# A change to a kernel

A Trainium2 kernel in raw Bass. Each change is traced through the code before it is run; then its result is given, and at the end why.

## The inputs

From the reference program:

~~~python
D_MODEL = 1024
BATCH = 1
SEQ = 512
DEPTH = 2
DEC_BATCH = 8
DEC_SEQ = 8
PAST_LEN = 256
PAGE_SIZE = 128
SSD_HEADS = 6
SSD_HEAD_DIM = 64
SSD_INNER = SSD_HEADS * SSD_HEAD_DIM
SSD_GROUPS = 2
SSD_STATE = 128
SSD_CONV = 4
SSD_CONV_DIM = SSD_INNER + 2 * SSD_GROUPS * SSD_STATE
SSD_CHUNK = 64
GLA_HEADS = 4
GLA_HEAD_K = 32
GLA_HEAD_V = 64
GLA_DK = GLA_HEADS * GLA_HEAD_K
GLA_DV = GLA_HEADS * GLA_HEAD_V
GLA_GATE_RANK = 16
GLA_TAU = 16.0
GLA_CHUNK = 16
ATT_HEADS = 6
ATT_HEAD_DIM = 64
ATT_DIM = ATT_HEADS * ATT_HEAD_DIM
DILATION_PATTERNS = ((128, 1), (512, 4), (2048, 16))
ATT_MAX_WINDOW = 2048
ATT_KEYS = DILATION_PATTERNS[0][0] // DILATION_PATTERNS[0][1] + 1
ATT_Q_BLOCK = 64
D_MIX = SSD_INNER + GLA_DV + ATT_DIM
IN_SPLITS = (SSD_INNER, SSD_CONV_DIM, SSD_HEADS,
             GLA_DK, GLA_DK, GLA_DV, GLA_DV, GLA_GATE_RANK,
             ATT_DIM, ATT_DIM, ATT_DIM)
D_IN_PROJ = sum(IN_SPLITS)
D_FF = ((8 * D_MODEL // 3 + 127) // 128) * 128
~~~

The reference program's inputs, by name, type and shape:

~~~text
x_prompt: float32 [1, 512, 1024]
x_sample: float32 [8, 8, 1024]
c_prompt: float32 [1, 1024]
c_sample: float32 [8, 1024]
state_ssd: float32 [2, 8, 6, 64, 128]
state_ssd_conv: float32 [2, 8, 3, 896]
state_gla: float32 [2, 8, 4, 32, 64]
cache_attn_k: float32 [2, 8, 256, 6, 64]
cache_attn_v: float32 [2, 8, 256, 6, 64]
w_in: float32 [2, 1024, 3222]
w_out: float32 [2, 1024, 1024]
ssd_conv_w: float32 [2, 4, 896]
ssd_conv_b: float32 [2, 896]
ssd_dt_bias: float32 [2, 6]
ssd_a_log: float32 [2, 6]
ssd_d: float32 [2, 6]
ssd_norm_w: float32 [2, 384]
gla_w_gate: float32 [2, 16, 128]
gla_b_gate: float32 [2, 128]
gla_norm_w: float32 [2, 64]
norm_w: float32 [2, 3, 1024]
w_mod: float32 [2, 1024, 9216]
b_mod: float32 [2, 9216]
ffn1_w_in: float32 [2, 1024, 5632]
ffn1_w_out: float32 [2, 2816, 1024]
ffn2_w_in: float32 [2, 1024, 5632]
ffn2_w_out: float32 [2, 2816, 1024]
norm_f: float32 [1024]
~~~

## The kernel

This version passes the check below. Parts that the changes do not touch are left out, as marked.

~~~python
import math
from contextlib import ExitStack
import concourse.bass as bass
from concourse import mybir
F32 = mybir.dt.float32
F32R = mybir.dt.float32r
I32 = mybir.dt.int32
ALU = mybir.AluOpType
ACT = mybir.ActivationFunctionType
AX = mybir.AxisListType
D = 1024
DEPTH = 2
SEQ = 512
# ... lines 14 to 17 left out
P = 128
# ... lines 19 to 32 left out
AH, AD = 6, 64
AI = AH * AD
NJ = AH * AD // P
NCH = SEQ // P
NTT = NCH + 1
# ... lines 38 to 48 left out
IN_UNITS = [("gqk", O_GQ, 256), ("lr", O_LR, 128), ("gv", O_GV, 256),
            ("aqk", O_AQ, 256), ("aqk", O_AQ + 256, 256), ("aqk", O_AQ + 512, 256),
            ("av", O_AV, 192), ("av", O_AV + 192, 192),
# ... lines 52 to 64 left out
def projection_groups():
    out = []
    for u, (kind, c0, width) in enumerate(IN_UNITS):
        nth = sum(1 for k, _, _ in IN_UNITS[:u] if k == kind)
        if kind in ("av", "gv"):
# ... lines 70 to 88 left out
def program(nc, A, O):
    ctx = ExitStack()
    with ctx:
# ... lines 92 to 98 left out
        def sem(name):
            if name not in stage_sems:
                stage_sems[name] = stage_ctx.enter_context(nc.semaphore(name))
            return stage_sems[name]
        retired = []
        def end_stage():
            for scope, _ in retired:
                scope.close()
            retired[:] = [(stage_ctx.pop_all(), list(stage_sems.values()))]
# ... lines 108 to 130 left out
        PS = ctx.enter_context(nc.psum_tensor("PS", [P, 8, 512], F32))
# ... lines 132 to 198 left out
        def unit_kind(n):
# ... lines 200 to 205 left out
            half, r = divmod(m, HF + DT)
# ... lines 207 to 339 left out
        def next_hi(e, unit):
            n, high, _ = unit
            e.wait_ge(w_ready[n % 2], 32 * (n // 2 + 1))
            e.activation(high, wslot[:, n % 2, 0:high.shape[-1]], ACT.Copy).then_inc(w_hi, 1)
        def next_lo(e, unit):
            n, high, low = unit
# ... lines 346 to 610 left out
        def prompt(h):
            return slice(h * HALF, min(SEQ, (h + 1) * HALF))
# ... lines 613 to 641 left out
        def tail_dve(e, q, m, banks, first_done, second_done, opening, before=lambda: None):
# ... lines 643 to 674 left out
        def ffn_block(l, q, k, m_gate, n0, next_units, pending):
# ... lines 676 to 678 left out
            if True:
# ... lines 680 to 757 left out
                with nc.Block(no_gpsimd_drain=True) as block:
# ... lines 759 to 946 left out
                    def _(e):
# ... lines 948 to 971 left out
                        def unit(half, n, i, opening=False, middle=None, ending=None):
                            g = tile_of(half, n, i)
                            u, s = g - PLAIN, unit_set(half, n)
                            if not opening:
                                gate_b(half, n - 1, i)
                            e.wait_ge(s_ready, 4 * u + 4)
                            hi_rest(n, i)
                            copy(g, 1, s1, s, 1)
                            if not opening or half == 0:
                                high_act(g - 1, g - 1 - half * HF)
                            if middle is None:
                                hi_gate(n + 1, i, lambda: e.wait_ge(prod, 6 * u + 2))
                            copy(g, 2, s2, s, 3)
                            if middle:
                                middle()
                            copy(g, 3, s7, s + 1, 4)
                            if middle is None:
                                e.wait_ge(s_ready, 4 * u + 7)
                                hi_sums()
                            e.wait_ge(comb, 3 * u + 1)
                            e.activation(s1, s1, ACT.Silu).then_inc(gate_ready, 1)
# ... lines 993 to 1061 left out
                        for half in range(2):
# ... lines 1063 to 1065 left out
                            unit(half, a, 0, opening=True)
                            if half == 0 and early:
                                keep_rows(-2)
                            pairs(e, a + 1, b - 1, lambda n, i: unit(half, n, i))
                            unit(half, b - 1, 0, middle=lambda: down_hi(e, b))
# ... lines 1071 to 1095 left out
                    def _(e):
# ... lines 1097 to 1153 left out
                        def unit(half, n, i, opening=False, middle=None):
                            g = tile_of(half, n, i)
                            u, s = g - PLAIN, unit_set(half, n)
                            if not opening:
                                second_half(g - 1)
                            if middle is None:
                                weight_sums(half, n + 1, i)
                            lo_rest(n, i, groups_of(g, 2))
                            if not opening or half == 0:
                                low_act(g - 1, g - 1 - half * HF)
                            if middle is None:
                                lo_gate(n + 1, i, groups_of(g + 1, 1))
                                last_sum(half, n + 1, i)
                            combine(s1, s + 2, 1, g, 2, 1)
                            if middle:
                                middle()
                            combine(s7, s, 2, g, 5, 3)
                            if middle is None:
                                lo_sums(groups_of(g + 1, 2))
                            combine(s2, s + 1, 3, g, 6, 2)
                            first_half(g)
# ... lines 1175 to 1277 left out
                        for half in range(2):
# ... lines 1279 to 1281 left out
                            unit(half, a, 0, opening=True)
                            pairs(e, a + 1, b - 1, lambda n, i: unit(half, n, i))
                            unit(half, b - 1, 0, middle=lambda: down_lo(e, b))
# ... lines 1285 to 1332 left out
        for l in range(DEPTH):
# ... lines 1334 to 1354 left out
            att_in = gla_in.enter_context(ExitStack())
            akT, av = scoped(att_in, "att_in", [(NJ, T), (NTT, AI)])
            gla_in2 = gla_in.enter_context(ExitStack())
            glr, gv = scoped(gla_in2, "gla_in", [(1, T), (NTT, GDV)])
            gqT, gkT, glr = gqk[:, 0, :], gqk[:, 1, :], glr[:, 0, :]
            oT = gqk
            q = "mx_"
            groups = GROUPS
            NG = len(groups)
            NU_IN = len(IN_UNITS)
            on_act = [g[1] in ("gr", "zx") or n % 2 == 0 for n, g in enumerate(groups)]
            kept_by = [sem("proj_kept_act") if a else sem("proj_kept_dve") for a in on_act]
            kept_no = [sum(1 for m in range(n + 1) if on_act[m] == on_act[n]) for n in range(NG)]
            last_group = [max(n for n, g in enumerate(groups) if g[0] == u) for u in range(NU_IN)]
            scope = ExitStack()
            hH, hL = [own(scope, q + n, [P, DT * T + P - TS], F32R) for n in ("hH", "hL")]
            own(scope, q + "weights", [P, 4 * SLOT])
            wH, wL = in_w
            att_t = own(scope, "att_prompt", [P, 2 * SEQ + 2 * SEQ + 2 * NCH * P])
            Sn, Pr, PT = carve(att_t, [(2, SEQ), (2, SEQ), (2, NCH, P)])
            tmp_t = own(scope, q + "tmp", [P, 2 * T])
            (tmp,), ts = carve(tmp_t, [(2, T)]), Sn[:, 0, :]
            pending = (2, 5)
            def bank_of(n):
                return 4 if n == 2 else 2 * (n % 2)
            def ring(d, h):
                m = (DT * h + d) % 4
                return tmp_t[:, m * HALF:m * HALF + prompt(h).stop - prompt(h).start]
            def tile_of_h(x, d, h):
                return x[:, d * T + prompt(h).start:d * T + prompt(h).stop]
            def samples_of_h(x):
                return x[:, 0:DT * T].rearrange("p (d t) -> p d t", t=T)[:, :, SEQ:T]
# ... lines 1387 to 1392 stand in the diff
            G, eG, kE, S0, St, Ws = carve(U_t, [(1, T), (1, T), (1, T), (NB, GDV), (2, GDV), (GH, TS)])
            X, qx, qE = carve(att_t, [(2, T), (2, T), (1, T)])
            kx = tmp
            (kEm,) = carve(att_t, [(NB, P)])
            masked = qx[:, 0, 0:GDV]
            cv = tmp
            oroot = [rms[:], tmp[:, 0, :]]
            cin_rows = gv.rearrange("p c v -> p (c v)")[:, 0:CT * P]
            G, ga, gb, eG, qE, kE, wg = [v[:, 0, :] for v in (G, eG, kE, eG, qE, kE, wg)]
            LEVELS = [None, 0, 1, 6, 5, 4, 3, 2]
            NLEV = len(LEVELS)
            HC = P // 2
            LEV_QK = [0] + [1 + 2 * n for n in range(NLEV - 1)]
            def lev_width(n):
                return T if n == 0 or LEVELS[n] <= 2 else SEQ
            def first(v, k):
                return v.rearrange("p (b t) -> p b t", t=2 ** (k + 1))[:, :, 0:2 ** k]
            def second(v, k):
                return v.rearrange("p (b t) -> p b t", t=2 ** (k + 1))[:, :, 2 ** k:2 ** (k + 1)]
            def lev_columns(n, v):
                return first(v, 0) if n == 0 else second(v, LEVELS[n])
            group_of = {k: min(n for n, g in enumerate(groups) if g[1] == k) for k in ("gqk", "lr", "gv", "aqk", "gr")}
            GATE_AT = group_of["gv"]
            LEV_AT = group_of["aqk"] - 1
            STATE_AT = LEV_AT + NLEV + 1
            group_of_tile = {g[4] - NJ: n for n, g in enumerate(groups) if g[1] == "zx"}
            ATT_FROM = last_group[max(u for u, x in enumerate(IN_UNITS) if x[0] in ("aqk", "av"))] + 1
            CONV_ORDER = [g[4] - NJ for g in groups if g[1] == "zx" and g[4] >= NJ]
            CIN_AT = 6
            def conv_of(s):
                i, odd = divmod(s - CIN_AT - 2, 2)
                return i if not odd and 0 <= i < CT else None
            SILU_AT = {19: CONV_ORDER[:3], 21: CONV_ORDER[3:6], 23: CONV_ORDER[6:]}
            DENSE_LAG = 2
            NS = NU + 3
            def group_at(s):
                n, part = divmod(s - DENSE_LAG, 2)
                return (ATT_FROM + n, part) if n >= 0 and ATT_FROM + n < NG else (None, 0)
            with nc.Block(no_gpsimd_drain=True) as block:
                @block.sync
                def _(e):
# ... lines 1434 to 1441 left out
                    for n in range(u_in + 2, u_out + 2):
                        if n == u_in + 4:
                            clear_retired(e)
                        if n == u_in + 11:
# ... lines 1446 to 1455 left out
                            for t in range(NTT):
# ... lines 1457 to 1462 left out
                                e.dma_start(dst, av[0:P if t < NCH else TS, t, :]).then_inc(sem("v_stored"), 16)
# ... lines 1464 to 1477 left out
                def _(e):
# ... lines 1479 to 1512 left out
                    def level(n):
# ... lines 1514 to 1524 left out
                        for c in range(NCH):
                            for h in range(GH):
                                r = slice(h * GK, (h + 1) * GK)
# ... lines 1528 to 1530 left out
                        if lev_width(n) == T:
                            for h in range(GH):
                                r = slice(h * GK, (h + 1) * GK)
# ... lines 1534 to 1546 left out
                    def gla_chunk(c):
# ... lines 1548 to 1556 left out
                        for p2 in range(2):
                            e.matmul(PS[:, 4 + p2, c * P:(c + 1) * P], St[:, c % 2, p2 * P:(p2 + 1) * P],
                                     qE[:, c * P:(c + 1) * P], start=True, stop=False, skip_group_check=True)
                            for h2 in range(2):
                                h = 2 * p2 + h2
                                ins = intra(PS[h2 * GV:(h2 + 1) * GV, 4 + p2, c * P:(c + 1) * P], slice(0, P), c,
                                            W[:, h, c * P:(c + 1) * P], h)
                        ins.then_inc(sem("gla_o"), 1)
                    def gla_sample_out():
                        e.wait_ge(sem("s0_loaded"), 16 * GH)
                        e.wait_ge(sem("gla_masked"), NCH)
                        for p2 in range(2):
                            for b in range(NB):
                                e.matmul(PS[:, 6, p2 * TS + b * NI:p2 * TS + (b + 1) * NI], S0[:, b, p2 * P:(p2 + 1) * P],
                                         qE[:, SEQ + b * NI:SEQ + (b + 1) * NI], start=(p2 == 0 and b == 0), stop=False,
                                         skip_group_check=True)
                        for h in range(GH):
                            p2, h2 = divmod(h, 2)
                            ins = intra(PS[h2 * GV:(h2 + 1) * GV, 6, p2 * TS:(p2 + 1) * TS], slice(0, TS), NCH,
                                        Ws[0:TS, h, :], h)
                        ins.then_inc(sem("gla_o"), 1)
                    def gla_norm_sums():
                        for p2 in range(2):
                            e.wait_ge(sem("o_squares"), p2 + 1)
                            e.wait_ge(sem("masks_loaded"), 16)
                            for h in range(2):
                                ins = e.matmul(PS[:, 4 + 2 * p2 + h, 0:HALF], bd64[:], halves(oroot[p2])[:, h, :],
                                               start=True, stop=True)
                            ins.then_inc(sem("o_sumsq"), 1)
                    def turn_cin():
                        e.wait_ge(sem("cin_loaded"), 16)
                        for c in range(CT):
                            ins = e.transpose(PS[:, 7, c * NC3:(c + 1) * NC3], cin_rows[0:NC3, c * P:(c + 1) * P],
                                              ident[0:NC3, 0:NC3])
                        ins.then_inc(sem("cin_turned"), 1)
                        e.wait_ge(sem("cin_kept"), 1)
                    def gla_sample_state():
                        e.wait_ge(sem("kEm_ready"), 1)
                        e.wait_ge(sem("o_root"), 2)
                        for b in range(NB):
                            ins = e.matmul(PS[:, 4 + b // 2, (b % 2) * GDV:(b % 2 + 1) * GDV], kEm[0:TS, b, :],
# ... lines 1598 to 1611 stand in the diff
                        for s in range(i + 1):
# ... lines 1613 to 1629 stand in the diff
                            e.wait_ge(sem(q + "h_ready"), lows(kt, h))
                            for c in range(2):
                                ins = products(e, [PS[:, bank_of(c) + h, 0:HALF]], [x[:, kt, c * P:(c + 1) * P] for x in w],
                                               [x_parts(hH, hL, kt)[h]], kt == 0, kt == DT - 1)
                                if h == 1 and kt == DT - 1:
                                    ins.then_inc(group_done, 1)
                    def third_group(h):
                        w = [slot_view(x, u_in + 1).rearrange("p (k n) -> p k n", k=DT) for x in (wH, wL)]
                        for kt in range(DT):
                            ins = products(e, [PS[:, bank_of(2) + h, 0:HALF]], [x[:, kt, :] for x in w],
                                           [x_parts(hH, hL, kt)[h]], kt == 0, kt == DT - 1)
                        return ins
                    e.wait_ge(w_split, u_in + 1)
                    first_groups(0)
                    second_sums(e, q)
                    e.wait_ge(w_split, u_in + 2)
                    third_group(0)
                    first_groups(1)
                    third_group(1).then_inc(group_done, 1)
                    e.wait_ge(sem("pads_ready"), 2)
                    for n in range(ATT_FROM):
                        if n >= 3:
                            group(n)
                        if n == GATE_AT:
                            gate_in()
                        if 0 <= n - LEV_AT < NLEV:
                            level(n - LEV_AT)
                        if n == STATE_AT:
                            turn_ke()
                        if 0 <= n - STATE_AT - 1 < NCH:
                            gla_chunk(n - STATE_AT - 1)
                        if n == STATE_AT + 1 + NCH:
                            gla_sample_out()
                        if n == STATE_AT + 2 + NCH:
                            gla_norm_sums()
                        if n == ATT_FROM - 1:
                            gla_sample_state()
                    for s in range(NS):
                        n, part = group_at(s)
                        if n is not None:
                            group(n, part, 2)
                        if s == 0:
# ... lines 1672 to 1683 stand in the diff
                    e.wait_ge(group_done, groups_after(u_in - 1) + n + 1)
                    def move(dst, src, f=None, scale=1.0):
                        if on_scalar:
                            return e.activation(dst, src, ACT.Copy if f is None else f, scale=scale)
                        if scale != 1.0:
                            return e.tensor_scalar(dst, src, scale, None, ALU.mult)
                        return e.tensor_copy(dst, src)
                    nt = P if c < NCH else TS
                    if kind == "aqk":
                        ins = move(halves((aqT if m < NJ else akT)[:, m % NJ, :]), bank2(b))
                    elif kind == "gqk":
                        if m == 0:
                            ins = move(halves(gqT), bank2(b), scale=GK ** -0.5)
                        else:
                            ins = move(halves(gkT), bank2(b))
                    elif kind == "lr":
                        move(halves(glr[0:RANK, :]), PS[0:RANK, b:b + 2, 0:HALF])
                        ins = move(halves(glr[DT_AT:DT_AT + SH, :]), PS[DT_AT:DT_AT + SH, b:b + 2, 0:HALF])
                    elif kind == "gr":
                        ins = move(halves(grT[:, m, :]), bank2(b), ACT.Silu)
                    elif kind in ("av", "gv"):
                        width = IN_UNITS[u][2]
                        dst = av[0:nt, c, m * width:(m + 1) * width] if kind == "av" else gv[0:nt, c, :]
                        ins = move(dst, PS[0:nt, b, 0:width])
                    elif m < 3:
                        ins = move(halves(zT[:, m, :]), bank2(b), ACT.Silu)
                    else:
                        t = m - 3
                        e.wait_ge(sem("gla_stored"), 16 * 2 * GH)
                        move(U[:, t, CONV - 1:CONV - 1 + HALF], PS[:, b, 0:HALF])
                        move(U[:, t, CONV - 1 + HALF:CONV - 1 + SEQ], PS[:, b + 1, 0:SEQ - HALF])
                        ins = move(Us[:, t, :, CONV - 1:],
                                   PS[:, b + 1, SEQ - HALF:HALF].rearrange("p (b i) -> p b i", i=NI))
                    ins.then_inc(kept_by[n], 1)
                @block.scalar
                def _(e):
                    def high(d, h):
                        e.wait_ge(sem(q + "t_ready"), DT * h + d + 1)
                        e.activation(tile_of_h(hH, d, h), ring(d, h), ACT.Identity, bias=mod_col(3, d))\
                            .then_inc(sem(q + "h_hi"), 1)
                    for d in range(DT):
                        high(d, 0)
                    second_root(e, q)
                    high(0, 1)
                    e.wait_ge(sem(q + "h_sample"), 1)
                    e.activation(samples_of_h(hH), ts.rearrange("p (d t) -> p d t", d=DT), ACT.Copy)\
                        .then_inc(sem(q + "h_hi_samples"), 1)
# ... lines 1731 to 1744 stand in the diff
                            .then_inc(sem("o_kept"), 1)
                    def lev_exp(n):
                        w = lev_width(n)
                        e.wait_ge(sem("lev_dist"), n)
                        e.activation(X[:, n % 2, 0:w], X[:, n % 2, 0:w], ACT.Exp).then_inc(sem("lev_exp"), 1)
                    def after_group(n):
                        if on_act[n]:
                            keep(e, n, True)
                        if n in last_group and groups[n][0] + 2 < NU_IN:
                            split_hi(e, wH, u_in + groups[n][0] + 2)
                    for n in range(ATT_FROM):
                        after_group(n)
                        if n == GATE_AT:
                            e.wait_ge(sem("gate_abs"), 1)
                            e.activation(ga, ga, ACT.Exp, scale=-1.0).then_inc(sem("gate_exp"), 1)
                            e.wait_ge(sem("dt_kept"), 4)
                            e.activation(dt_abs, dt_abs, ACT.Exp, scale=-1.0).then_inc(sem("dt_exp"), 1)
                            e.wait_ge(sem("ssd_params"), 16 * 3)
                            e.activation(alog6, alog6, ACT.Exp).then_inc(sem("dt_ln"), 1)
                            e.wait_ge(sem("gate_exp"), 1)
                            e.activation(ga, ga, ACT.Ln, bias=ones[:, 0:1]).then_inc(sem("gate_ln"), 1)
                            e.wait_ge(sem("dt_one"), 1)
                            e.activation(dt_ln, dt_one, ACT.Ln).then_inc(sem("dt_ln"), 1)
                        if n == GATE_AT + 2:
                            e.wait_ge(sem("g_sum"), 1)
                            e.activation(eG, G, ACT.Exp).then_inc(sem("eG_ready"), 1)
                            e.wait_ge(sem("g_end"), 2)
                            e.activation(kE, gb, ACT.Exp, scale=-1.0).then_inc(sem("kE_exp"), 1)
                            lev_exp(1)
                        if n == GATE_AT + 3:
                            lev_exp(2)
                        if 0 <= n - LEV_AT < NLEV - 3:
# ... lines 1777 to 1786 left out
                                .then_inc(sem("oT_kept"), 1)
                            e.wait_ge(sem("oT_kept"), 2)
                            for p2 in range(2):
                                e.activation(oroot[p2], oT[:, p2, :], ACT.Square).then_inc(sem("o_squares"), 1)
                        if n == STATE_AT + 2 + NCH:
                            for p2 in range(2):
                                e.wait_ge(sem("o_sumsq"), p2 + 1)
                                e.activation(halves(oroot[p2]), bank2(4 + 2 * p2), ACT.Sqrt, scale=1.0 / GV, bias=epsc[:])\
                                    .then_inc(sem("o_root"), 1)
                    def first_tap(i):
                        t = CONV_ORDER[i]
                        w0, cb = convw[:, t:t + 1], cols[:, R_CONVB + t:R_CONVB + t + 1]
                        n = group_of_tile[t]
                        e.wait_ge(kept_by[n], kept_no[n])
                        if i == 0:
                            e.wait_ge(sem("u_pads"), 1)
                            e.wait_ge(sem("cin_kept"), 1)
                            e.wait_ge(sem("o_scaled"), 2)
                        if i >= 2:
                            e.wait_ge(sem("conv_done"), i - 1)
                        e.activation(cv[:, i % 2, 0:SEQ], U[:, t, 0:SEQ], ACT.Identity, scale=w0, bias=cb)\
                            .then_inc(sem("conv_first"), 1)
                        e.activation(cv[:, i % 2, SEQ:T].rearrange("p (b i) -> p b i", i=NI), Us[:, t, :, 0:NI],
                                     ACT.Identity, scale=w0, bias=cb).then_inc(sem("conv_first"), 1)
                    for s in range(NS):
                        if 1 <= s <= NU:
                            exps(s - 1)
                        n, part = group_at(s)
                        if part:
                            after_group(n)
                        if conv_of(s) is not None:
                            first_tap(conv_of(s))
# ... lines 1819 to 1825 stand in the diff
                    link = Link(e, q + "norm_step")
                    s3 = ts.rearrange("p (d t) -> p d t", d=DT)
                    s4 = ts.rearrange("p (d b i) -> p d b i", d=DT, i=NI)
                    def scale_half(d, h):
                        if DT * h + d >= 4:
                            e.wait_ge(sem(q + "h_ready"), lows((d - 4) % DT, h if d >= 4 else 0))
                        scale_x(e, 1, d, h, ring(d, h)).then_inc(sem(q + "t_ready"), 1)
                    def low(d, h):
                        e.wait_ge(sem(q + "h_hi"), DT * h + d + 1)
                        shift_low(e, 1, d, tile_of_h(hL, d, h), ring(d, h), tile_of_h(hH, d, h))\
                            .then_inc(sem(q + "h_ready"), 1)
                    scale_half(0, 0)
                    for d in range(1, DT):
                        scale_half(d, 0)
                        low(d - 1, 0)
                    low(DT - 1, 0)
                    finish_x(e, q, pending, small[:, 512:512 + TS])
                    sample_scale(e, link, 1, s4)
                    second_inverse(e, q)
                    scale_half(0, 1)
                    sample_rms(e, link, s3)
                    sample_shift(e, 1, s4).then_inc(sem(q + "h_sample"), 1)
                    scale_half(1, 1)
                    e.wait_ge(sem(q + "h_hi_samples"), 1)
                    e.tensor_tensor(samples_of_h(hL), s3, samples_of_h(hH).bitcast(F32), ALU.subtract)\
                        .then_inc(sem(q + "h_ready"), 1)
                    low(0, 1)
                    for d in range(2, DT):
                        scale_half(d, 1)
                        low(d - 1, 1)
                    low(DT - 1, 1)
# ... lines 1857 to 1863 stand in the diff
                        e.scalar_tensor_tensor(out=Sn[:, u % 2, 0:w], in0=PS[:, 4 + u % 2, 0:w], scalar=-scale,
                                               in1=nwin[:, SEQ - w:SEQ], op0=ALU.mult, op1=ALU.add)\
                            .then_inc(sem("neg_scores"), 1)
# ... lines 1867 to 1879 stand in the diff
                        e.tensor_copy(PT[:, u % 2, 0:i + 1, :],
                                      PS[:, 6, 0:(i + 1) * P].rearrange("p (s t) -> p s t", t=P))\
                            .then_inc(sem("pt_kept"), 1)
                    gla = Link(e, "gla_step")
                    def gates():
                        e.wait_ge(sem("gate_in"), 1)
                        e.tensor_scalar(halves(G), bank2(4), cols[:, R_BGATE:R_BGATE + 1], None, ALU.add)\
                            .then_inc(sem("gate_biased"), 1)
                        e.wait_ge(sem("gate_biased"), 1)
                        absolute(e, ga, G).then_inc(sem("gate_abs"), 1)
                        gla(e.tensor_scalar(gb, G, 0.0, None, ALU.min))
                    dt = Link(e, "dt_step")
                    by_head = lambda x: x.rearrange("p (c h) -> p c h", h=SH)
                    def dt_in():
                        e.wait_ge(sem("ssd_params"), 16 * 3)
                        e.wait_ge(sem("dt_zero"), 1)
                        e.wait_ge(sem("dt_turned"), 1)
                        n = NCH * SH
                        e.tensor_tensor(by_head(dt_x[:, 0:n]), by_head(PS[:, 6, 0:n]), bc(bias6, 1, NCH), ALU.add)\
                            .then_inc(sem("dt_kept"), 1)
                        e.tensor_tensor(dt_x[0:TS, n:], PS[0:TS, 6, n:n + SH], bias6[0:TS], ALU.add)\
                            .then_inc(sem("dt_kept"), 1)
                        e.wait_ge(sem("dt_kept"), 2)
                        absolute(e, dt_abs, dt_x).then_inc(sem("dt_kept"), 1)
                        e.tensor_scalar(dt_pos, dt_x, 0.0, None, ALU.max).then_inc(sem("dt_kept"), 1)
                        e.wait_ge(sem("dt_exp"), 1)
                        e.tensor_scalar(dt_one, dt_abs, 1.0, None, ALU.add).then_inc(sem("dt_one"), 1)
                    def dt_out():
                        for h2 in range(2):
                            r = slice(h2 * 64, (h2 + 1) * 64)
                            e.tensor_copy(dcol[r, :], d6[r, h2:SH:2])
                        e.tensor_tensor(batch4, bsel[:, 0:NB // 2], bsel[:, NB // 2:], ALU.add)
# ... lines 1912 to 1922 left out
                    def gla_norm(p2):
                        e.wait_ge(sem("o_root"), p2 + 1)
                        gla(e.reciprocal(oroot[p2], oroot[p2]))
                        e.tensor_tensor(oT[:, p2, :], oT[:, p2, :], oroot[p2], ALU.mult).then_inc(sem("o_scaled"), 1)
# ... lines 1927 to 2046 left out
                            for h in range(GH):
                                lev_keep(v, h)
                            if v == 0:
                                e.wait_ge(sem("kE_exp"), 1)
                                e.tensor_tensor(kE, kE, gkT, ALU.mult).then_inc(sem("kE_ready"), 1)
                                e.wait_ge(sem("eG_ready"), 1)
                                e.tensor_tensor(qE, eG, gqT, ALU.mult).then_inc(sem("kE_ready"), 1)
                        if n == STATE_AT:
                            e.wait_ge(sem("kEt_kept"), 2)
                            e.tensor_tensor(kEm[0:TS], bc(kEt[0:TS, NCH, :], 1, NB), bc(bsel[:], 2, P), ALU.mult)\
                                .then_inc(sem("kEm_ready"), 1)
                            e.wait_ge(sem("gla_zero"), 2)
                        if 0 <= n - STATE_AT - 1 < NCH:
                            gla_state(n - STATE_AT - 1)
                        if n == STATE_AT + 2 + NCH:
                            dt_out()
                        if n == STATE_AT + 1 + NCH:
                            e.wait_ge(sem("gla_o"), NCH + 1)
                            e.tensor_tensor(S0[:], S0[:], bc(eG[:, SEQ + NI - 1:T:NI], 2, GDV), ALU.mult)\
                                .then_inc(sem("gla_new"), 1)
                        if n == ATT_FROM - 1:
                            e.wait_ge(sem("gla_new"), 1)
                            e.wait_ge(sem("gla_new_local"), 1)
                            flat = S0.rearrange("p b v -> p (b v)")
                            e.tensor_tensor(flat, PS[:, 4:8, :].rearrange("p b n -> p (b n)"), flat, ALU.add)\
                                .then_inc(sem("gla_new"), 1)
                    for s in range(NS):
                        if 1 <= s <= NU:
                            normalize(s - 1)
                        n, part = group_at(s)
                        if part:
                            after_group(n)
                        if s < NU:
                            negate(s)
                        if 0 <= s - 2 < NU:
                            keep_pt(s - 2)
                        if s in (1, 4):
                            gla_norm(s // 4)
                        if s == CIN_AT:
                            e.wait_ge(sem("gla_stored"), 16 * 2 * GH)
                            e.wait_ge(sem("cin_turned"), 1)
                            e.tensor_copy(Us[:, :, :, 0:CONV - 1],
                                          PS[:, 7, 0:CT * NC3].rearrange("p (c b r) -> p c b r", c=CT, b=NB))\
                                .then_inc(sem("cin_kept"), 1)
                        if conv_of(s) is not None:
                            taps(conv_of(s))
            scope.close()
            gla_in2.close()
            end_stage()
            scope = ExitStack()
            ring, qbd, KT, Sd, PTd, ktok, rows = scoped(
                scope, "dec", [(4, 2, AI), (NJ, 2, P), (2, NJ, PAST), (NJ, PAST + TS), (NJ, 5 * P), (2, AI), (1, CT * P)])
            (h0T, xdt, Bt, Gm, E_, EC, cbm, xdE, xdEs, ST, Btm, aexp, yb) = scoped(
                scope, "ssd", [(2, SI), (2, SI), (2, SG * SN), (2, SH * P), (2, SH, P), (2, SH, P), (SG, P),
                               (1, SI), (1, SI), (2, SI), (NB // 2, SG * SN), (SH, SP_), (2 * NJ, P)])
            h0n, stT = scoped(scope, "ssd_out", [(NB, NJ, P), (NJ, P)])
            rows, xdE, xdEs = rows[:, 0, :], xdE[:, 0, :], xdEs[:, 0, :]
            def key_rows(t):
                return ktok[:, t, :] if t < 2 else h0n[:, t - 2].rearrange("p j n -> p (j n)")
            nmaxd, rsumd = small[:, 2 * NU:2 * NU + NJ], small[:, 2 * NU + NJ:2 * NU + 2 * NJ]
            R3 = SH // SG
            PSf = PS.rearrange("p b n -> p (b n)")
            dec_scores, new_scores = PSf[:, 0:NJ * PAST], PSf[:, NJ * PAST:NJ * (PAST + TS)]
            ring_loaded = [sem(f"ring_loaded{i}") for i in range(4)]
            ORD = [0, 1, 2, NCH, 3]
            NP_ = len(ORD)
            NK = 2 * NP_
            KEYS_AT = [(0, 1), (2, 3), (4, 5), (6, 7)]
            NKB = len(KEYS_AT)
            VALUES_AT = {NK - 3: (0, 2, 4, 6), NK - 2: (1, 3, 5, 7)}
            V_ORDER = [b for k in sorted(VALUES_AT) for b in VALUES_AT[k]]
            PNEW = 4 * P
            def masked_p(j, m, s):
                at = (2 * m + s) * P
                return PTd[:, j, at:at + P]
            NEW_BANKS = (2, 3, 0)
            ssd_stored = sem("ssd_stored")
            def prompts_before(p):
                return sum(1 for c in ORD[:p] if c < NCH)
            def tok(c):
                return (slice(c * P, (c + 1) * P), P) if c < NCH else (slice(SEQ, T), TS)
            with nc.Block(no_gpsimd_drain=True) as block:
# ... lines 2129 to 2174 left out
                def _(e):
# ... lines 2176 to 2183 left out
                    def segments(k):
                        p, g = divmod(k, 2)
# ... lines 2186 to 2206 left out
                    def outputs(p):
# ... lines 2208 to 2219 left out
                        for h in range(SH):
                            j, h2 = divmod(h, 2)
# ... lines 2222 to 2245 left out
                    def old_state_out(p, b):
                        e.wait_ge(sem("h0T_kept"), b + 1)
                        for h in range(SH):
                            j, h2 = divmod(h, 2)
# ... lines 2250 to 2254 left out
                    def new_states(half):
# ... lines 2256 to 2261 left out
                        r = slice(32 * half, 32 * half + 32)
                        for h in range(SH):
                            j, h2 = divmod(h, 2)
# ... lines 2265 to 2296 left out
                    def scores(b):
                        if b == 0:
                            e.wait_ge(sem("ktok_kept"), NTT)
                            e.wait_ge(sem("qbd_ready"), 4)
                        e.wait_ge(sem("ky_kept"), b + 1)
                        r = slice(32 * (b // 2), 32 * (b // 2) + 32)
                        for j in range(NJ):
                            ins = e.matmul(dec_scores[r, j * PAST:(j + 1) * PAST], qbd[:, j, b % 2, r], KT[:, b % 2, j, :],
                                           start=(b % 2 == 0 and j % 2 == 0), stop=(b % 2 == 1), skip_group_check=True)
                        ins.then_inc(sem("k_used"), 1)
# ... lines 2307 to 2318 left out
                    def values_of_new():
                        e.wait_ge(sem("dec_pt_kept"), NJ)
                        for j in range(NJ):
                            e.matmul(PS[:, 1, j * P:(j + 1) * P], PTd[0:TS, j, PNEW:PNEW + P],
                                     av[0:TS, NCH, j * P:(j + 1) * P], start=(j == 0), stop=False, skip_group_check=True)
                    def values(bs):
                        first = V_ORDER.index(bs[0])
                        for i in range(4):
                            e.wait_ge(ring_loaded[i], 16 * (2 + first // 4 + 1))
                        for j in range(NJ):
                            for s in range(2):
                                for i, b in enumerate(bs):
                                    r = slice(32 * (b // 2), 32 * (b // 2) + 32)
                                    ins = e.matmul(PS[r, 1, j * P:(j + 1) * P], masked_p(j, b % 2, s)[:, r],
                                                   ring[:, i, s, j * P:(j + 1) * P], start=False,
                                                   stop=(first == 4 and s == 1), skip_group_check=True)
                        ins.then_inc(sem("v_used"), 1)
# ... lines 2336 to 2346 left out
                    for k in range(NK):
                        p, g = divmod(k, 2)
                        if k == NKB + 1:
                            segments(k + 1)
                        for b in KEYS_AT[k] if k < NKB else ():
                            turn_keys(b)
                            if b >= 1:
                                scores(b - 1)
                            if g == 1 and b == KEYS_AT[k][0]:
                                segments(k + 1)
                        if k == NKB:
                            scores(NB - 1)
# ... lines 2359 to 2361 left out
                        if k in VALUES_AT:
                            values(VALUES_AT[k])
# ... lines 2364 to 2407 left out
                def _(e):
                    def exps(k):
                        p, g = divmod(k, 2)
                        c = ORD[p]
                        _, n = tok(c)
                        hs = slice(g * R3, (g + 1) * R3)
# ... lines 2414 to 2442 left out
                    for k in range(NK):
                        p, g = divmod(k, 2)
# ... lines 2445 to 2469 left out
                    for h2 in range(2):
                        r = slice(h2 * AD, (h2 + 1) * AD)
# ... lines 2472 to 2488 left out
                def _(e):
# ... lines 2490 to 2508 left out
                    def causal(k):
                        p, g = divmod(k, 2)
# ... lines 2511 to 2517 left out
                    def parts(k):
                        p, g = divmod(k, 2)
                        c = ORD[p]
                        s, n = tok(c)
                        hs = slice(g * R3, (g + 1) * R3)
                        half = slice(g * R3 * SP_, (g + 1) * R3 * SP_)
# ... lines 2524 to 2571 left out
                    def new_state(b):
                        half, q = divmod(b, NB // 2)
# ... lines 2574 to 2582 left out
                    for h2 in range(2):
                        for m in range(2):
                            r = slice(h2 * AD, (h2 + 1) * AD)
# ... lines 2586 to 2593 left out
                    for k in range(NK):
                        p, g = divmod(k, 2)
# ... lines 2596 to 2821 left out
_OUTS = [("y_p", (1, SEQ, D)), ("y_s", (NB, NI, D)),
# ... lines 2823 to 2825 left out
         ("k_p", (DEPTH, 1, SEQ, AH, AD)), ("k_s", (DEPTH, NB, NI, AH, AD)),
         ("v_p", (DEPTH, 1, SEQ, AH, AD)), ("v_s", (DEPTH, NB, NI, AH, AD))]
# ... lines 2828 to 2833 left out
    arrays, ins, outs = {}, {}, {}
# ... lines 2835 to 2837 left out
        ins[name] = nc.dram_tensor(f"in_{name}", a.shape, _mybir.dt.from_np(a.dtype), kind="ExternalInput").ap()
# ... lines 2839 to 2843 left out
~~~

## The check

Each version is built for the chip and then run in the instruction-level simulator with its race detector on. The run must end, and the outputs must be finite and agree with the reference within bounds. A version can fail by a data race, a semaphore race, a deadlock, NaN or inf, wrong values, a read of memory that it has not written, or a refusal by the build. The simulator fills memory that was never written with NaN and refuses most reads of bytes that still belong to an earlier tile.

## Change 1, to the kernel above

~~~diff
--- before.py
+++ after.py
@@ -1387,6 +1387,8 @@
             def lows(d, h):
                 return d + 1 if h == 0 else DT + 1 + d + 1
             NU = AH * NCH
+            def unit(u):
+                return 2 * (u // (2 * NCH)) + u % 2, u // 2 % NCH
             scale = AD ** -0.5
             nmax, rsum = small[:, 0:NU], small[:, NU:2 * NU]
             W, kEt, wg = carve(mix_t, [(GH, SEQ), (NTT, P), (1, P)])
@@ -1598,14 +1600,14 @@
                                            gv[0:TS, NCH, :], start=True, stop=True)
                         ins.then_inc(sem("gla_new_local"), 1)
                     def scores(u):
-                        h, i = divmod(u, NCH)
+                        h, i = unit(u)
                         r = slice((h % 2) * AD, (h % 2 + 1) * AD)
                         if u >= 2:
-                            e.wait_ge(sem("neg_scores"), u - 1)
+                            e.wait_ge(sem("neg_scores"), u if u % 2 == 0 else u - 1)
                         e.matmul(PS[:, 4 + u % 2, 0:(i + 1) * P], aqT[r, h // 2, i * P:(i + 1) * P],
                                  akT[r, h // 2, 0:(i + 1) * P], start=True, stop=True).then_inc(sem("scored"), 1)
                     def turn(u):
-                        i = u % NCH
+                        _, i = unit(u)
                         e.wait_ge(sem("p_ready"), u + 1)
                         if u >= 1:
                             e.wait_ge(sem("pt_kept"), u)
@@ -1613,17 +1615,18 @@
                             ins = e.transpose(PS[:, 6, s * P:(s + 1) * P], Pr[:, u % 2, s * P:(s + 1) * P], ident[:])
                         ins.then_inc(sem("pt_turned"), 1)
                     def values(u):
-                        h, i = divmod(u, NCH)
-                        r = slice((h % 2) * AD, (h % 2 + 1) * AD)
-                        e.wait_ge(sem("pt_kept"), u + 1)
-                        if u >= 1:
+                        _, i = unit(u)
+                        e.wait_ge(sem("pt_kept"), u + 2)
+                        if u >= 2:
                             e.wait_ge(sem("o_kept"), u)
-                        if u == CIN_AT - 3:
+                        if u == CIN_AT - 4:
                             turn_cin()
                         for s in range(i + 1):
-                            ins = e.matmul(PS[r, 7, 0:P], av[:, s, h * AD:(h + 1) * AD], PT[:, u % 2, s, :],
-                                           start=(s == 0), stop=(s == i))
-                        ins.then_inc(sem("o_done"), 1)
+                            for v in (u, u + 1):
+                                h, _ = unit(v)
+                                ins = e.matmul(PS[(h % 2) * AD:(h % 2 + 1) * AD, 7, 0:P], av[:, s, h * AD:(h + 1) * AD],
+                                               PT[:, v % 2, s, :], start=(s == 0), stop=(s == i))
+                        ins.then_inc(sem("o_done"), 2)
                     def first_groups(h):
                         w = [slot_view(x, u_in).rearrange("p (k n) -> p k n", k=DT) for x in (wH, wL)]
                         for kt in range(DT):
@@ -1672,12 +1675,13 @@
                             for m in range(ATT_FROM - 2, ATT_FROM):
                                 e.wait_ge(kept_by[m], kept_no[m])
                             e.wait_ge(sem("gla_new"), 2)
-                        if s < NU:
+                        if s < NU and s % 2 == 0:
                             scores(s)
+                            scores(s + 1)
+                        if 0 <= s - 4 < NU and s % 2 == 0:
+                            values(s - 4)
                         if 0 <= s - 2 < NU:
                             turn(s - 2)
-                        if 0 <= s - 3 < NU:
-                            values(s - 3)
                 def keep(e, n, on_scalar):
                     u, kind, form, c, m = groups[n]
                     b = bank_of(n)
@@ -1731,14 +1735,14 @@
                     for d in range(1, DT):
                         high(d, 1)
                     def exps(u):
-                        w = (u % NCH + 1) * P
+                        w = (unit(u)[1] + 1) * P
                         e.wait_ge(sem("neg_max"), u + 1)
                         if u >= 2:
                             e.wait_ge(sem("pt_turned"), u - 1)
                         e.activation(Pr[:, u % 2, 0:w], Sn[:, u % 2, 0:w], ACT.Exp, scale=-1.0, bias=nmax[:, u:u + 1],
                                      accum_out=rsum[:, u:u + 1]).then_inc(sem("exps_done"), 1)
                     def o_copy(u):
-                        h, i = divmod(u, NCH)
+                        h, i = unit(u)
                         r = slice((h % 2) * AD, (h % 2 + 1) * AD)
                         e.wait_ge(sem("o_done"), u + 1)
                         e.activation(aqT[r, h // 2, i * P:(i + 1) * P], PS[r, 7, 0:P], ACT.Copy)\
@@ -1819,7 +1823,8 @@
                         for t in SILU_AT.get(s, ()):
                             e.wait_ge(sem("conv_done"), CONV_ORDER.index(t) + 1)
                             e.activation(xc[:, t, :], xc[:, t, :], ACT.Silu)
-                        if 0 <= s - 3 < NU:
+                        if 0 <= s - 4 < NU and s % 2 == 0:
+                            o_copy(s - 4)
                             o_copy(s - 3)
                 @block.vector
                 def _(e):
@@ -1857,7 +1862,7 @@
                     e.wait_ge(sem("masks_loaded"), 16)
                     link = Link(e, "att_step")
                     def negate(u):
-                        w = (u % NCH + 1) * P
+                        w = (unit(u)[1] + 1) * P
                         e.wait_ge(sem("scored"), u + 1)
                         if u >= 2:
                             e.wait_ge(sem("exps_done"), u - 1)
@@ -1867,13 +1872,13 @@
                         e.wait_ge(sem("neg_scores"), u + 1)
                         e.tensor_reduce(nmax[:, u:u + 1], Sn[:, u % 2, 0:w], AX.X, ALU.min).then_inc(sem("neg_max"), 1)
                     def normalize(u):
-                        w = (u % NCH + 1) * P
+                        w = (unit(u)[1] + 1) * P
                         e.wait_ge(sem("exps_done"), u + 1)
                         link(e.reciprocal(rsum[:, u:u + 1], rsum[:, u:u + 1]))
                         e.tensor_scalar(Pr[:, u % 2, 0:w], Pr[:, u % 2, 0:w], rsum[:, u:u + 1], None, ALU.mult)\
                             .then_inc(sem("p_ready"), 1)
                     def keep_pt(u):
-                        i = u % NCH
+                        _, i = unit(u)
                         e.wait_ge(sem("pt_turned"), u + 1)
                         if u >= 2:
                             e.wait_ge(sem("o_done"), u - 1)
~~~

### Trace

1. Hunks in order.
- 1387: adds `unit(u)`, mapping a step to (head, query block).
- 1598, `scores`/`turn`: new indices; even `u` waits `neg_scores` at `u` instead of `u - 1`; banks 4, 5, 6.
- 1613, `values`: handles a pair `u, u + 1` in bank 7; waits `pt_kept` at `u + 2` and `o_kept` at `u`; `turn_cin` moves from u 3 to u 2; `o_done` rises by 2.
- 1672, tensor loop: two `scores` on even s, then `values(s - 4)`, and only then `turn(s - 2)`.
- 1731: `exps` width and `o_copy` index.
- 1819: two `o_copy` calls on even s.
- 1857, 1867: `negate`, `normalize`, `keep_pt` use the new block index.

2. Indices. NCH = 4 and AH = 6, so NU = 24. unit(0) = (0, 0), unit(1) = (1, 0), unit(7) = (1, 3), unit(8) = (2, 0), unit(23) = (5, 3). Every (head, block) pair occurs once, and the two members of a pair share i and h // 2. `rsum` and `nmax` columns go by u only. The other functions named `unit` in print are local to their own nested functions, and `next_hi` takes a parameter of that name, so no printed use is shadowed wrongly.

3. Does the loop reach everything? NS = 27, so s runs 0 to 26. `values(s - 4)` runs at s = 4, 6, ..., 26 for u = 0, 2, ..., 22, and `o_copy` covers 0 to 23. `turn` covers 0 to 23 at s = 2 to 25. Nothing is dropped.

4. Do the early scores overwrite a live bank? `scores(2)` at s = 2 writes bank 4, last read by `negate(0)`. It waits `neg_scores` at 2, so negates 0 and 1 are both done. `scores(3)` writes bank 5, last read by `negate(1)`, and waits at 2 as well. At u = 22 the wait is 22, which covers `negate(20)` and `negate(21)`. The banks are safe.

5. Do two open accumulation groups in bank 7 spoil one another? The even head writes partitions 0 to 63 and the odd head 64 to 127. The Trainium skill's PSUM page says the first matmul of a group clears written bits over the bank on the quadrants it writes, and that groups in different quadrants are independent. Quadrants 0, 1 and 2, 3 are disjoint, so each `start=(s == 0)` leaves the other sum alone. Both matmuls contract over all 128 partitions, so they are not different row tiles.

6. Is `o_done` with +2 enough for its readers? After `values(0)` it is 2, after `values(2)` it is 4. `o_copy(0)` and `o_copy(1)` wait 1 and 2, both after the last matmul of the pair; the PSUM page has matmuls complete in program order. `keep_pt(2)` overwrites PT slot 0 and waits 1, met only by 2, when the readers of slots 0 and 1 are done. `keep_pt(3)` waits 2. `values(2)` waits `o_kept` 2, so bank 7 has been copied out. No reuse is early. The Trainium skill speaks of compute increments of 1; whether the builder takes 2 on a matmul is not shown by the printed lines.

7. First trips of the queues.
- Tensor: s = 0 scores 0, 1; s = 2 scores 2, 3, then turn 0; s = 3 turn 1; s = 4 scores 4, 5, values 0, turn 2; s = 5 turn 3.
- Vector: s = 2 normalize 1, negate 2, keep_pt 0; s = 3 normalize 2, negate 3, keep_pt 1; s = 4 normalize 3, negate 4, keep_pt 2.
- Scalar: `exps(s - 1)` at s.

At s = 4 `values(0)` needs `pt_kept` 2, given by `keep_pt(1)` in Vector trip 3, which needs turn 1 from Tensor trip 3. `turn(2)` after it needs `p_ready` 3 (normalize 2, Vector trip 3) and `pt_kept` 2. `keep_pt(2)` in Vector trip 4 needs `pt_turned` 3 and `o_done` 1; both come from Tensor trip 4. The trip closes, because `values(0)` itself needs nothing from Vector trip 4.

8. Trip s = 6 holds `turn_cin`. Is its wait compatible with the new place of `turn`? CIN_AT = 6, so `if u == CIN_AT - 4:` is true for u = 2, which is `values(2)` at s = 6. The Tensor queue is: `scores(6)`, `scores(7)`, `values(2)`, then `turn(4)`. `scores(6)` waits `neg_scores` 6, met by `negate(5)` in Vector trip 5. `values(2)` waits `pt_kept` 4, met by `keep_pt(3)` in trip 5 after `turn(3)`, and `o_kept` 2, met in Scalar trip 4. Then `turn_cin` transposes, raises `cin_turned`, and ends with `e.wait_ge(sem("cin_kept"), 1)`. The queue stops there until `cin_kept` rises.

9. Who raises `cin_kept`? The printed increment is on the Vector copy into `Us` under `if s == CIN_AT:`. In Vector trip 6 the order is `normalize(5)`, a dense group's `after_group` if any, `negate(6)`, `if 0 <= s - 2 < NU: keep_pt(s - 2)` with u = 4, `gla_norm` not at this s, then the copy. `keep_pt(4)` opens with `e.wait_ge(sem("pt_turned"), u + 1)`, that is 5.

10. Count of `pt_turned` at that moment: turns 0, 1, 2, 3 were issued at s = 2, 3, 4, 5, so it is 4. The fifth is `turn(4)`, which the new loop places after `values(2)` in the same trip. Tensor is blocked inside `values(2)` on `cin_kept`; Vector is blocked in `keep_pt(4)` on `pt_turned` 5, before the copy that raises `cin_kept`. Neither can move.

11. Did the old order have this cycle? Before the change trip 6 issued `turn(4)` and only then `values(3)` with `turn_cin`, so `pt_turned` reached 5, `keep_pt(4)` ran and the copy followed. The swap of `values` and `turn` creates the cycle; renaming CIN_AT - 3 to CIN_AT - 4 keeps the trip at 6 but not the order inside it.

12. Can the Scalar engine break it? `o_copy(2)` waits `o_done` 3, which lies behind the blocked `values(2)`; `first_tap` waits `cin_kept` itself. No printed Scalar line raises either semaphore. A hidden second increment of `cin_kept` is not in evidence.

13. Remaining places, briefly. `exps(u)` overwrites `Pr` slot u % 2 after `pt_turned` u - 1, so turn u - 2 has finished. `o_copy(u)` overwrites the `aqT` block of unit u, whose scores were long since consumed through `scored` and `neg_scores`. These close.

14. Ranking: the cycle at s = 6 of the first layer is certain on every schedule and follows from printed lines. The only earlier possibility is a refusal of the +2 increment, which nothing printed supports. The forecast is a deadlock: Tensor waits for `cin_kept`, Vector for the fifth `pt_turned`.

Verdict before the run: it deadlocks (chance of passing: 3 in 100).

### Result

The version deadlocked.

~~~text
DeadlockException: Deadlock detected!
simulate(): machine quiescent with 23 timeline(s) still parked — deadlock:
  Core 0: PE waits for DVE, DVE waits for PE.
  The program has branches, so an instruction said to be still to come may never run.
  Core 0: PE is stuck at I-5893 (Matmult, kernel.py:1627): cin_kept (Sem215) is 0 and must be >= 1. DVE I-7324 (TensorCopy, kernel.py:2093) would add 1, but comes 3 instructions after I-7320, where DVE is stuck.
  Core 0: DVE is stuck at I-7320 (EventSemaphore, just before kernel.py:1885): pt_turned (Sem210) is 4 and must be >= 5. PE I-5901 (Matmult, kernel.py:1615) would add 1, but comes 7 instructions after I-5893, where PE is stuck; 19 more instructions would add to it.
  Core 0: PL is stuck at I-7646 (EventSemaphore, just before kernel.py:2176): barrier_Pool_Activation_PE_DVE_SP_gather (Sem96) is 0 and m
~~~

## Trying a fix

Step 10 found it: PE I-5893 in `values(2)` lacks `cin_kept` (0 of 1), while DVE I-7320 in `keep_pt(4)` lacks the fifth `pt_turned`. The `Us` copy needs no turn, so placing it before `keep_pt` breaks the cycle and leaves the paired Tensor order intact.

~~~diff
--- before.py
+++ after.py
@@ -2084,8 +2084,4 @@
                         if s < NU:
                             negate(s)
-                        if 0 <= s - 2 < NU:
-                            keep_pt(s - 2)
-                        if s in (1, 4):
-                            gla_norm(s // 4)
                         if s == CIN_AT:
                             e.wait_ge(sem("gla_stored"), 16 * 2 * GH)
@@ -2094,4 +2090,8 @@
                                           PS[:, 7, 0:CT * NC3].rearrange("p (c b r) -> p c b r", c=CT, b=NB))\
                                 .then_inc(sem("cin_kept"), 1)
+                        if 0 <= s - 2 < NU:
+                            keep_pt(s - 2)
+                        if s in (1, 4):
+                            gla_norm(s // 4)
                         if conv_of(s) is not None:
                             taps(conv_of(s))
~~~

At s = 6 Vector needs only `scores(6)` and `cin_turned`, both issued before Tensor waits. The copy raises `cin_kept`, then `values(2)` and `turn(4)` supply `o_done` 4 and `pt_turned` 5 for `keep_pt(4)`. Bank 7 stays guarded. The remaining risk is that `values(2)` is the first pair to interleave two open groups in bank 7, which the stopped run never reached; their quadrants are disjoint, so a pass is likely. Chance of passing: 82 in 100.

The patched version passed the check.

The run confirms that the cycle is gone and that the interleaved groups in bank 7 pass this check; the patched version was not run on a chip. The patch cures the fault and keeps the pairing. It gives up only that `keep_pt(4)` may run before the `Us` copy. Issuing `turn` before `values` on Tensor would not mend it alone: `keep_pt(4)` also waits for `o_done` 3, and the count stays 2 until `values(2)` gets past its wait for `cin_kept`. The forecast's "needs only" is false: `exps_done` and `gla_stored` are awaited too.

## Why change 1 failed

A queue blocked on a wait issues nothing behind it, so the answer to a handshake must not stand behind a wait that needs work queued after the handshake. The rule comes from the code and the message. The old Tensor order kept it: when `turn_cin` ran in `values(3)`, `turn(4)` and `values(2)` had both been issued, and these give the `pt_turned` 5 and the `o_done` 3 that `keep_pt(4)` awaits. The hang guide lists an unsatisfiable set of waits as a cause of a hang, so a chip would hang too (not run).

The trace in hindsight. The forecast was right. Steps 8 to 10 decided it and hold. Step 11 is right that the old order was free of the cycle and that the swap puts `pt_turned` 5 behind the handshake, but it is wrong to lay the deadlock on the swap alone. The pairing with `turn_cin` at the head of `values(2)` puts `o_done` 3 behind the handshake as well, so `keep_pt(4)` would block there even with `turn(4)` issued first.

Step 6 left the `+2` on `o_done` open; the build accepted it, since the program ran. Step 12 found no second raise of `cin_kept` in evidence; the message names only the DVE copy. The patched version keeps the pairing in bank 7 and the `+2`, and it passed, which agrees with step 5 on the disjoint quadrants.

To carry over. When a change moves, merges or swaps work around a blocking handshake on one engine's queue, walk that trip on the partner engine and check that no wait ahead of the answering instruction needs anything queued behind the handshake.
